# A change to a kernel

A Trainium2 kernel in raw Bass. Each change is traced through the code before it is run; then its result is given, and at the end why.

## The inputs

From the reference program:

~~~python
D_MODEL = 1024
BATCH = 1
SEQ = 512
DEPTH = 2
N_A_LAYERS = DEPTH // 2
N_B_LAYERS = DEPTH - N_A_LAYERS
HG_HEADS = 8
HG_DIM = D_MODEL // HG_HEADS
HG_CHUNK = 32
SW_Q_HEADS = 16
SW_KV_HEADS = 4
SW_HEAD_DIM = D_MODEL // SW_Q_HEADS
SW_GROUP = SW_Q_HEADS // SW_KV_HEADS
SW_WINDOW = 128
REL_BUCKETS = 32
REL_MAX_DIST = 128
FFN_DIM = 2816
CONV_WIDTH = 3
ALPHA = (2.0 * DEPTH) ** 0.25
BETA = (8.0 * DEPTH) ** -0.25
LN_EPS = 1e-5
RMS_EPS = 1e-6
DEPTH_2 = 1
HEAD_DIM = 64
MIX_WIDTH = D_MODEL
POOL_WIDTH = MIX_WIDTH // 4
POOL_GROUPS = 4
POOL_GROUP_DIM = POOL_WIDTH // POOL_GROUPS
POOL_WINDOWS = (2, 4, 8, 16)
FOX_WIDTH = MIX_WIDTH // 2
FOX_HEADS = FOX_WIDTH // HEAD_DIM
MEM_HEADS = 4
MEM_WIDTH = MEM_HEADS * HEAD_DIM
N_MEM = 256
Q_BLOCK = 128
EPS = 1e-6
SPLIT_SIZES = (POOL_WIDTH, POOL_WIDTH, FOX_WIDTH, FOX_WIDTH, FOX_WIDTH, FOX_HEADS, FOX_WIDTH, MEM_WIDTH, MEM_WIDTH)
IN_WIDTH = sum(SPLIT_SIZES)
_drawn_inputs = setup_inputs
def setup_inputs(seed=0):
    out = dict(first_inputs(seed))
    for name, value in second_inputs(seed + 1).items():
        if name != "x":
            out[name + "_2"] = value
    return out
def setup_inputs(seed=0):
    import zlib
    import numpy as np
    out = dict(_drawn_inputs(seed))
    spreads = {}
    factors = {'hgrn_lb_logits': 4.292,
     'hgrn_gnorm_w': 8.0,
     'swa_sinks': 8.0,
     'rel_bias': 4.137,
     'ffn_conv_b': 8.0,
     'norm_g_2': 6.59,
     'pool_scale_2': 8.0,
     'fox_q_g_2': 8.0,
     'fox_k_g_2': 8.0,
     'mem_norm_g_2': 8.0,
     'mem_q_g_2': 8.0,
     'mem_k_g_2': 8.0}
    for name, (base, spread) in spreads.items():
        noise = np.random.default_rng([zlib.crc32(name.encode()), seed]).standard_normal(out[name].shape)
        drawn = base * np.exp(spread * noise) if base else spread * noise
        out[name] = __import__('jax').numpy.asarray(drawn.astype(out[name].dtype))
    for name, factor in factors.items():
        out[name] = (out[name] * factor).astype(out[name].dtype)
    return out
~~~

## The kernel

This version passes the check below. Parts that the changes do not touch are left out, as marked.

~~~python
from contextlib import ExitStack
import numpy as np
import concourse.bass as bass
from concourse import mybir
F32 = mybir.dt.float32
F32R = mybir.dt.float32r
U32 = mybir.dt.uint32
ALU = mybir.AluOpType
ACT = mybir.ActivationFunctionType
AX_X = mybir.AxisListType.X
P = 128
D = 1024
KB = D // P
T = 512
TT = T // P
FFN = 2816
FB = FFN // P
DEPTH = 2
# ... lines 19 to 24 stand in the diff
LN_EPS = 1e-5
RMS_EPS = 1e-6
NEG = -1e30
TINY = 2.0 ** -64
SCALE = 64 ** -0.5
BUCKETS = 32
NUDGE = 48
POOL_WINDOWS = (2, 4, 8, 16)
N_HG = 0
N_HO = N_HG + 16
N_F0 = N_HO + 4
N_D0 = N_F0 + FB
N_KV = N_D0 + FB // 2
N_SO = N_KV + 6
N_F1 = N_SO + 4
N_D1 = N_F1 + FB
N_MEM = N_D1 + FB // 2
N_V = N_MEM + 2
N_QM = N_V + 2
N_FG = N_QM + 1
N_QK0 = N_FG + 1
N_GM = N_QK0 + 1
N_OUT = N_GM + 8
N_ALL = N_OUT + 4
PARAMS = [("lb", 16), ("gnorm", 1), ("conv_w", 264), ("conv_b", 88), ("mix_g", 16), ("mix_b", 16),
          ("ffn_g", 16), ("ffn_b", 16), ("norm_g", 8), ("mem_g", 8), ("pool_scale", 2),
          ("fox_qg", 1), ("fox_kg", 1), ("mem_qg", 1), ("mem_kg", 1), ("forget_b", 1)]
CONSTS = [("ident", P), ("mean", P), ("mean64", P), ("causal", P), ("carry", T), ("eps_ln", 1),
          ("eps_rms", 1), ("one", 1)]
def columns(table):
    at, out = 0, {}
    for name, n in table:
        out[name] = (at, at + n)
        at += n
    return out, at
PCOL, NPAR = columns(PARAMS)
CCOL, NCON = columns(CONSTS)
def build(nc, stream, x_t, mem_t, params, consts, masks, sinks, rel_in, w_pool, out):
    bias_rows = nc.dram_tensor("bias_rows", (P, SWH, 2 * P), F32).ap()
    forget_rows = nc.dram_tensor("forget_rows", (8, T), F32).ap()
    bias_toeplitz = bass.AP(bias_rows.tensor, P, [[SWH * 2 * P - 1, P], [2 * P, SWH], [1, P]])
    forget_bcast = [bass.AP(forget_rows.tensor, 2 * T * j, [[0, P], [T, 2], [1, T]]) for j in range(4)]
    sinks_bcast = bass.AP(sinks.tensor, 0, [[0, P], [1, SWH]])
    with ExitStack() as ctx:
        def sb(name, shape, dt=F32, scope=ctx):
            return scope.enter_context(nc.sbuf_tensor(name, shape, dt))
        def sem(name):
            return ctx.enter_context(nc.semaphore(name))
        SINK = sb("SINK", [P, SWH])
        LB = sb("LB", [P, 4, 8])
        SMALL = sb("SMALL", [P, 3, 3, 4])
        PAD = sb("PAD", [P, 1])
        with ExitStack() as s:
            KK1, BB1, QQ1 = (sb(n, [P, 2, T], F32, s) for n in ("KK1", "BB1", "QQ1"))
            VV1 = sb("VV1", [P, TT, 2 * P], F32, s)
        H = sb("H", [P, KB, T])
        AH = sb("AH", [P, KB, T], F32R)
        AL = sb("AL", [P, KB, T], F32R)
        RAW = [sb(f"RAW{s}", [P, 2048]) for s in range(2)]
        WH = [sb(f"WH{s}", [P, 2048], F32R) for s in range(2)]
        WL = [sb(f"WL{s}", [P, 2048], F32R) for s in range(2)]
        PAR = sb("PAR", [P, NPAR])
        CON = sb("CON", [P, NCON])
        with ExitStack() as s:
            SQH, RH = sb("SQH", [P, T], F32, s), sb("RH", [P, T], F32, s)
        with ExitStack() as s:
            MTA = sb("MTA", [P, 4, MEM], F32, s)
        MASK, SB = sb("MASK", [P, LEVELS - 1, P]), sb("SB", [P, 2, P])
        with ExitStack() as s:
# ... lines 94 to 125 left out
        with ExitStack() as s:
# ... lines 127 to 130 left out
            with ExitStack() as s1:
# ... lines 132 to 136 left out
                SS = sb("SS", [P, 2, TT, P], F32, s1)
# ... lines 138 to 208 left out
        bank = [ctx.enter_context(nc.psum_tensor(f"pair{i}", [P, 2, T], F32)) for i in range(4)]
        def bk(i):
            return bank[i // 2][:, i % 2]
# ... lines 212 to 230 left out
        level_shifted, level_exp, level_made, level_mm, level_picked = (
            sem(n) for n in ("level_shifted", "level_exp", "level_made", "level_mm", "level_picked"))
# ... lines 233 to 294 left out
        LN_LAST = (N_HO + 3, N_D0 + 10, N_SO + 3, N_D1 + 10)
        LN_AT = (range(8), DOWN_BANK, SO_BANK, DOWN_BANK)
        LN_PAIRS = ((2, 3, 1, 0), (0, 2, 3, 1), (0, 3, 2, 1), (0, 2, 3, 1))
        LN_SUMS = ((4, 5), (4, 5), (6, 7), (4, 5))
# ... lines 299 to 310 left out
        def _(sp):
# ... lines 312 to 327 left out
            def load_extra(n):
                i = EXTRAS.index(n)
# ... lines 330 to 375 left out
            sp.wait_ge(e_lo, 2 * EXTRAS.index(N_MEM + 1) + 2)
# ... lines 377 to 413 left out
        def _(pe):
            def three(out_, wh, wl, xh, xl, start, stop, shared=False):
                pe.matmul(out_, wh, xh, start=start, stop=False, skip_group_check=shared)
                pe.matmul(out_, wh, xl, start=False, stop=False, skip_group_check=shared)
                return pe.matmul(out_, wl, xh, start=False, stop=stop, skip_group_check=shared)
            def lo_ready(n, part, skip=None):
                if isinstance(n, int) and n in EXTRAS:
                    pe.wait_ge(e_lo, 2 * EXTRAS.index(n) + part // 2 + 1)
# ... lines 422 to 455 left out
            def row_chunk(n, slot, j, xh, xl, first, last, ms=range(8), at=range(8), skip=None):
                wh, wl = wrows(slot)
                for m in ms:
                    if m % 2 == 0:
                        lo_ready(n, m // 2, skip)
                    for k in range(2):
                        xk = bass.ds(2 * j + k, 1)
                        mm = three(bk(at[m]), wh[:, k, m * P:m * P + P], wl[:, k, m * P:m * P + P],
# ... lines 464 to 468 left out
            def last_rows(idx, xh, xl):
                at, last = LN_AT[idx], LN_LAST[idx]
                def block(n, half, m, done):
                    wh, wl = wrows(slot(n))
                    ts = cols_of(half)
                    for k in range(2):
                        row = 2 * (n - last + 1) + k
                        mm = three(bk(at[m])[:, ts], wh[:, k, m * P:m * P + P], wl[:, k, m * P:m * P + P],
# ... lines 477 to 499 left out
            def first_sums(idx, power):
                out_ = bk(LN_SUMS[idx][power])[:, cols_of(0)]
                if power:
                    pe.wait_ge(y2_added, 2 * idx + 1)
                else:
                    pe.wait_ge(y_ready, 8 * idx + 5)
                    pe.wait_ge(y_added, 2 * idx + 1)
                pe.matmul(out_, con["mean"], (SS2 if power else SY3)[:, 0, 0], start=True, stop=True).then_inc(y_summed, 1)
            def half_sums(idx):
                ts = cols_of(1)
                first, second = (bk(b)[:, ts] for b in LN_SUMS[idx])
                pe.wait_ge(y_ready, 8 * idx + 8)
                pe.wait_ge(y_added, 2 * idx + 2)
                for c in range(2):
                    pe.matmul(first, con["mean"], SY3[:, 1, c], start=c == 0, stop=False)
                p = LN_PAIRS[idx][3]
                for m in (2 * p, 2 * p + 1):
                    mm = pe.matmul(first, con["mean"], H[:, m, ts], start=False, stop=m % 2 == 1)
                mm.then_inc(y_summed, 1)
                pe.wait_ge(y2_added, 2 * idx + 2)
                for c in range(2):
                    pe.matmul(second, con["mean"], SS2[:, 1, c], start=c == 0, stop=False)
                pe.wait_ge(y_squared, 8 * idx + 8)
                for c in range(2):
                    mm = pe.matmul(second, con["mean"], SQ2[:, 1, 3, c], start=False, stop=c == 1)
                mm.then_inc(y_summed, 1)
            def next_chunks(idx):
                c0 = LN_LAST[idx] + 1
                ks = [2 * p + c for p in LN_PAIRS[idx] for c in range(2)]
                banks = {c0 + c: tuple(bk(2 * pair + m) for m in range(2)) for c, pair in enumerate(LN_NEXT[idx])}
                def part(n, half, places):
                    wh, wl = wcols(slot(n))
                    ts = cols_of(half)
                    for i in places:
                        k = ks[i]
                        if half == 0 and i % 2 == 0:
                            lo_ready(n, k // 2)
                        if (half, i) == (0, 0):
                            pe.wait_ge(y_ready, 8 * idx + 6 + n - c0)
                        if i < 2 or i % 2 == 0:
                            pe.wait_ge(a_ready, 8 + 10 * idx + 5 * half + LN_MADE[i])
                        for m in range(2):
                            mm = three(banks[n][m][:, ts], wh[:, k, m * P:m * P + P], wl[:, k, m * P:m * P + P],
                                       AH[:, k, ts], AL[:, k, ts], i == 0, i == KB - 1)
                    if half == 1 and i == KB - 1:
                        mm.then_inc(w_used, 1)
                for places in ((0, 1), (2, 3)):
                    part(c0, 0, places)
                    part(c0 + 1, 0, places)
                half_sums(idx)
                if idx == 1:
                    pe.wait_ge(m_added, 1)
                    pe.matmul(bk(6)[:, 0:MEM], con["mean"], MS[:, 0], start=True, stop=True).then_inc(m_summed, 1)
                part(c0, 0, range(4, 8))
                part(c0 + 1, 0, range(4, 8))
                for places in ((0, 1), (2, 3), range(4, 8)):
                    part(c0, 1, places)
                    part(c0 + 1, 1, places)
            def hgrn(it, last):
                kk, bb, qq, vv = KK[it % 2], BB[it % 2], QQ[it % 2], VV[it % 2]
                pair_a, pair_b = bank[2], bank[3]
                def level(lv):
                    out_ = pair_b if lv in (0, 3, 4, 6) else pair_a
                    if lv < LEVELS:
                        pe.wait_ge(level_made, 7 * it + lv + 1)
                    m = 64 >> lv
                    for h in range(2):
                        for c in range(TT):
                            cs = slice(c * P, c * P + P)
                            if lv < 2:
                                for b in range(0, P, 2 * m):
                                    early, late = (slice(c * P + b + x, c * P + b + x + m) for x in (0, m))
                                    mm = pe.matmul(out_[b:b + m, h, late], KT_[:, lv % 2, h, early], QT[:, lv % 2, h, late], start=True, stop=True)
# ... lines 573 to 579 stand in the diff
                    pe.wait_ge(level_picked, 8 * it + 1)
                    for h in range(2):
                        for c in range(TT - 1):
                            mm = pe.transpose(pair_b[:, h, c * P:c * P + P], KD[:, h, c * P:c * P + P], con["ident"])
                    mm.then_inc(kd_turned, 1)
                def chunk_states():
                    pe.wait_ge(kd_copied, it + 1)
                    pe.wait_ge(v_copied, it + 1)
                    pe.wait_ge(level_picked, 8 * it + 3)
                    for h in range(2):
                        for c in range(TT - 1):
                            mm = pe.matmul(pair_a[:, h, c * P:c * P + P], KD[:, h, c * P:c * P + P],
                                           vv[:, c, h * P:h * P + P], start=True, stop=True)
                    mm.then_inc(kv_mm, 1)
                def outputs():
                    pe.wait_ge(state_made, it + 1)
                    pe.wait_ge(level_picked, 8 * it + 8)
                    for h in range(2):
                        for c in range(TT):
                            cs = slice(c * P, c * P + P)
                            if c:
                                pe.matmul(pair_a[:, h, cs], ST[:, h, (c - 1) * P:c * P], QI[:, h, cs], start=True, stop=False)
                            mm = pe.matmul(pair_a[:, h, cs], vv[:, c, h * P:h * P + P], SS[:, h, c], start=c == 0, stop=True)
                    mm.then_inc(o_mm, 1)
                def sums():
                    pe.wait_ge(o_squared, it + 1)
                    for h in range(2):
                        mm = pe.matmul(pair_b[:, h], con["mean"], E1[:, h], start=True, stop=True)
                    mm.then_inc(o_summed, 1)
                def cols(n, banks, piece):
                    col_chunk(n, n % 2, banks, AH, AL, ks=(2 * piece, 2 * piece + 1))
                def gate(piece):
                    if piece == 0:
                        pe.wait_ge(q_made, it + 1)
                    cols(HG_G[it], (bk(0), bk(1)), piece)
                def forget(piece):
                    if piece == 0:
                        pe.wait_ge(v_copied, it + 1)
                    cols(HG_F[it + 1], (bk(2), bk(3)), piece)
                def query(piece):
                    if piece == 0:
                        pe.wait_ge(gate_made, it + 1)
                    cols(HG_Q[it + 1], (bk(0), bk(1)), piece)
                def value(piece):
                    if piece == 0:
                        pe.wait_ge(f_sig, it + 2)
                    values(it + 1, (piece,))
                def mixed(j, m):
                    if m == 0:
                        pe.wait_ge(gate_made, 4)
                    if m == 2:
                        pe.wait_ge(v_copied, 4)
                        pe.wait_ge(o_ready, 2 * j + 2)
                    row_chunk(N_HO + j, (N_HO + j) % 2, j, OH, OL, j == 0, False, ms=(m,))
                gate(0)
                if it:
                    pe.wait_ge(o_rstd, it)
                else:
                    pe.wait_ge(rows_made, 1)
                level(0)
                gate(1)
                if it:
                    pe.wait_ge(o_free, it)
                level(1)
                gate(2)
                turn_kd()
                if not last:
                    gate(3)
                pe.wait_ge(level_picked, 8 * it + 2)
                level(2)
                if last:
                    gate(3)
                else:
                    forget(0)
                pe.wait_ge(kd_copied, it + 1)
                level(3)
                if not last:
                    forget(1)
# ... lines 658 to 670 stand in the diff
                    mixed(0, 0)
                else:
                    query(0)
                pe.wait_ge(level_picked, 8 * it + 5)
                level(6)
                if last:
# ... lines 677 to 684 stand in the diff
                    sums()
                    mixed(1, 3)
                    mixed(1, 0)
                    mixed(1, 1)
                else:
                    query(2)
                    query(3)
                    outputs()
                    value(0)
                    value(1)
                    sums()
                    value(2)
                    value(3)
            def values(it, ts):
                n = HG_V[it]
                outs = [bk(2 + i // 2)[:, 256 * (i % 2):256 * (i % 2) + 256] for i in range(TT)]
                tok_chunk(n, n % 2, outs, 0, 256, AH, AL, ts=ts)
            pe.wait_ge(zeros_made, 1)
            for _ in range(WARM):
                pe.matmul(bk(6)[:, 0:T // 2], SS[:, 0, 0], SS[:, 1, 0:2], start=True, stop=True)
            col_chunk(HG_F[0], 0, (bk(2), bk(3)), AH, AL, ready=(a_ready, 0))
            pe.wait_ge(rel_loaded, 32)
            pe.matmul(bk(7)[0:SWH, 0:2 * P], REL[:, 0:SWH], REL[:, SWH:SWH + 2 * P], start=True, stop=True).then_inc(rel_mm, 1)
            col_chunk(HG_Q[0], 1, (bk(0), bk(1)), AH, AL)
            pe.wait_ge(f_sig, 1)
            values(0, (0, 1, 2, 3))
            pe.wait_ge(consts_in, 48)
            for it in range(4):
                hgrn(it, it == 3)
            def mix_rest():
                pe.wait_ge(o_rstd, 4)
                pe.wait_ge(o_free, 4)
                for j in range(2):
                    pe.wait_ge(o_ready, 2 * j + 2)
                    row_chunk(N_HO + j, (N_HO + j) % 2, j, OH, OL, j == 0, False, ms=range(4, 8))
                last_rows(0, OHN, OLN)
            def ffn(layer, n_in, n_down):
                s0, skip = slot(n_in + 2), extras_before(n_in + 2)
                def pair(j, wait=True):
                    n = n_in + 2 * j
                    if wait:
                        pe.wait_ge(u_read, FB * layer + 2 * j - 1)
                    col_chunk(n, s0, (bk(0), bk(1)), AH, AL, skip=skip)
                    pe.wait_ge(u_read, FB * layer + 2 * j)
                    col_chunk(n + 1, 1 - s0, (bk(2), bk(3)), AH, AL, skip=skip)
                pair(1, wait=False)
                with pe.Fori(2, FB // 2) as j:
                    pair(j)
                s1 = slot(n_down)
                def down(j, s):
                    pe.wait_ge(g_ready, 11 * layer + j + 1)
                    row_chunk(n_down + j, s, j, GH, GL, False, False, at=DOWN_BANK, skip=skip)
                pe.wait_ge(g_ready, 11 * layer + 1)
                row_chunk(n_down, s1, 0, GH, GL, True, False, ms=range(4), at=DOWN_BANK)
                pe.wait_ge(u_read, FB * (layer + 1))
                row_chunk(n_down, s1, 0, GH, GL, True, False, ms=range(4, 8), at=DOWN_BANK)
                with pe.Fori(0, 4) as i:
                    down(2 * i + 1, 1 - s1)
                    down(2 * i + 2, s1)
                pe.wait_ge(g_ready, 11 * layer + 11)
                last_rows(1 + 2 * layer, GHN, GLN)
            mix_rest()
            next_chunks(0)
            ffn(0, N_F0, N_D0)
            next_chunks(1)
            def sw_half(c, piece, m):
                if (piece, m) == (0, 0):
                    pe.wait_ge(qb_copied, c)
# ... lines 753 to 768 left out
            def sw_mixed(j, ms):
                row_chunk(N_SO + j, slot(N_SO + j), j, OH, OL, j == 0, False, ms=ms, at=SO_BANK)
# ... lines 771 to 926 left out
            def turn(i):
# ... lines 928 to 930 left out
                for x in range(2):
                    for at in range(0, w, P):
                        mm = pe.transpose(bk(2 + x)[:, at:at + P], PL2[:, i % 3, x, at:at + P], con["ident"])
# ... lines 934 to 953 left out
            def mixed_out(j, ms):
                row_chunk(N_OUT + j, slot(N_OUT + j), OUT_PAIR[j], OH, OL, j == 0, j == 3, ms=ms, at=OUT_BANK)
# ... lines 956 to 1038 left out
        def _(act):
# ... lines 1040 to 1049 left out
            def split_extra(n):
                i, w = EXTRAS.index(n), slot(n)
# ... lines 1052 to 1074 left out
            def rstd(out_, in_, scale, eps):
                act.activation(out_, in_, ACT.Ln, bias=eps, scale=scale)
                act.drain()
                return act.activation(out_, out_, ACT.Exp, scale=-0.5)
            def split_hg(n):
                split_next(n)
            def forget(it):
                act.preload_act_table_set("sigmoid_and_others")
                if it >= 2:
                    act.wait_ge(o_ready, 2 * it - 2)
                act.wait_ge(w_used, HG_F[it] + 1)
                act.activation(E1[:, :, :], bank[1][:, :, :], ACT.Sigmoid).then_inc(f_sig, 1)
                act.preload_act_table_set("natural_log_exp_and_others")
                split_hg(HG_F[it])
                act.wait_ge(fg_made, it + 1)
                act.activation(E1[:, :, :], E1[:, :, :], ACT.Ln).then_inc(lf_made, 1)
            def query(it):
                act.preload_act_table_set("silu_and_others")
                if it >= 2:
                    act.wait_ge(level_picked, 8 * it - 8)
                act.wait_ge(w_used, HG_Q[it] + 1)
                act.activation(QQ[it % 2][:, :, :], bank[0][:, :, :], ACT.Silu).then_inc(q_made, 1)
                act.preload_act_table_set("natural_log_exp_and_others")
            def gate(it):
# ... lines 1099 to 1102 left out
                act.activation(E2[:, :, :], bank[0][:, :, :], ACT.Silu).then_inc(gate_made, 1)
                act.preload_act_table_set("natural_log_exp_and_others")
            def value(it):
# ... lines 1106 to 1108 left out
                act.activation(VV[it % 2][:, :, :].rearrange("p (a b) c -> p a (b c)", a=2), bank[1][:, :, :], ACT.Copy).then_inc(v_copied, 1)
                split_hg(HG_V[it])
            def expo(it, lv):
                act.wait_ge(level_shifted, 7 * it + lv + 1)
                act.activation(DD[:, lv % 2], DD[:, lv % 2], ACT.Exp).then_inc(level_exp, 1)
# ... lines 1114 to 1121 left out
            def hgrn(it, last):
# ... lines 1123 to 1125 left out
                act.activation(KD[:, :, 0:3 * P], bank[3][:, :, 0:3 * P], ACT.Copy).then_inc(kd_copied, 1)
# ... lines 1127 to 1132 left out
                else:
# ... lines 1134 to 1137 left out
                    forget(it + 1)
# ... lines 1139 to 1147 left out
                act.activation(E1[:, :, :], bank[2][:, :, :], ACT.Square).then_inc(o_squared, 1)
                act.wait_ge(o_summed, it + 1)
                rstd(E1[:, :, :], bank[3][:, :, :], float(D // P), con["eps_rms"]).then_inc(o_rstd, 1)
                if not last:
                    value(it + 1)
            forget(0)
# ... lines 1154 to 1173 left out
            def layer_norm(idx, g, b, load=None):
# ... lines 1175 to 1211 left out
                if idx == 3:
# ... lines 1213 to 1225 left out
                    act.activation(SQH[:, :].rearrange("p (t c) -> p t c", t=2), bank[0][:, :, 0:MEM], ACT.Square).then_inc(n_squared, 1)
# ... lines 1227 to 1329 left out
            def sw_query(c):
                pair = bank[1] if c == 0 else bank[3]
# ... lines 1332 to 1334 left out
            act.activation(KT[:, :, :], bank[0][:, :, :], ACT.Copy).then_inc(k_copied, 1)
# ... lines 1336 to 1341 left out
            act.activation(VT[:, :, :].rearrange("p (a b) c -> p a (b c)", a=2), bank[3][:, :, :], ACT.Copy).then_inc(v_copied_sw, 1)
# ... lines 1343 to 1391 left out
            act.activation(VF[:, 0:2], bank[2][:, :, :], ACT.Copy).then_inc(fox_v, 1)
            split_next(N_V)
            act.wait_ge(w_used, N_V + 2)
            act.activation(VF[:, 2:4], bank[3][:, :, :], ACT.Copy).then_inc(fox_v, 1)
# ... lines 1396 to 1416 left out
            for u in range(20):
# ... lines 1418 to 1427 left out
                act.activation(PT2[:, u % 2, :, 0:w], bank[1][:, :, 0:w], ACT.Copy).then_inc(pt_ready, 1)
                if u == 0:
                    head_rstd(4, 5)
                if u == 1:
                    act.preload_act_table_set("silu_and_others")
                    act.wait_ge(w_used, N_GM + 1)
                    act.activation(SG[:, 0:2], bank[3][:, :, :], ACT.Silu).then_inc(sg_made, 1)
# ... lines 1435 to 1462 left out
        def _(dve):
# ... lines 1464 to 1466 left out
                dve.wait_ge(first_hi, q + 1)
                dve.tensor_tensor(WL[0][:, part], RAW[0][:, part], WH[0][:, part].bitcast(F32), ALU.subtract).then_inc(first_lo, 1)
                for m in ks:
                    dve.wait_ge(x_high, m + 1)
                    dve.tensor_tensor(AL[:, m], H[:, m], AH[:, m].bitcast(F32), ALU.subtract).then_inc(a_ready, 1)
            def split_lo(n):
                if n in BY_DVE:
                    dve.wait_ge(w_hi, hi_done(n))
                    raw, wh, wl = RAW[n % 2][:, :], WH[n % 2][:, :], WL[n % 2][:, :]
                    if n >= N_HO:
                        raw, wh, wl = (a.rearrange("p (k c) -> p k c", k=2) for a in (raw, wh, wl))
                    for half in range(2):
                        part = (slice(None), slice(None), slice(512 * half, 512 * half + 512)) if n >= N_HO else (slice(None), slice(1024 * half, 1024 * half + 1024))
                        dve.tensor_tensor(wl[part], raw[part], wh[part].bitcast(F32), ALU.subtract).then_inc(hg_lo, 1)
            dve.wait_ge(par_in, 16)
            lb = par["lb"].rearrange("p (l h) -> p l h", l=2)
            dve.tensor_tensor(LB[:, 0], lb[:, 0], lb[:, 1], ALU.max)
            dve.drain()
            for i in range(2):
                ins = dve.tensor_tensor(LB[:, 2 + i], lb[:, i], LB[:, 0], ALU.subtract)
            ins.then_inc(lb_shifted, 1)
            dve.memset(SB[:, :, :], 0.0)
            split_lo(HG_Q[0])
            dve.memset(QT[:, :, :, :], 0.0)
            dve.memset(KT_[:, :, :, :], 0.0)
            dve.wait_ge(lb_exp, 1)
            dve.tensor_tensor(LB[:, 1], LB[:, 2], LB[:, 3], ALU.add)
            dve.drain()
            dve.reciprocal(LB[:, 1], LB[:, 1])
            dve.drain()
            dve.tensor_tensor(LB[:, 0], LB[:, 2], LB[:, 1], ALU.mult)
            dve.drain()
            dve.tensor_scalar(LB[:, 1], LB[:, 0], -1.0, 1.0, ALU.mult, ALU.add)
            dve.wait_ge(consts_in, 48)
            dve.wait_ge(rel_mm, 1)
            dve.tensor_copy(ROWS[:, :], bk(7)[0:SWH, 0:2 * P]).then_inc(rows_made, 1)
            dve.drain()
            def forget(it):
                dve.wait_ge(f_sig, it + 1)
                for h in range(2):
                    col = slice(2 * it + h, 2 * it + h + 1)
                    dve.tensor_scalar(E1[:, h], E1[:, h], LB[:, 1, col], LB[:, 0, col], ALU.mult, ALU.add)
                dve.drain()
                dve.tensor_scalar(KK[it % 2][:, :, :], E1[:, :, :], -1.0, 1.0, ALU.mult, ALU.add)
                dve.drain()
                dve.tensor_scalar(E1[:, :, :], E1[:, :, :], TINY, None, ALU.max).then_inc(fg_made, 1)
            def scan(it):
                dve.wait_ge(lf_made, it + 1)
                for h in range(2):
                    ins = dve.tensor_tensor_scan(BB[it % 2][:, h], con["carry"], E1[:, h], 0.0, ALU.mult, ALU.add)
                ins.then_inc(b_made, 1)
                dve.drain()
            def shift(it, lv):
                m = 64 >> lv
                b4, d4 = halves(BB[it % 2][:, :, :], m), halves(DD[:, lv % 2], m)
                mid = b4[:, :, 0, m - 1:m].broadcast_to([P, 2 * T // (2 * m), m])
                dve.tensor_tensor(d4[:, :, 1], b4[:, :, 1], mid, ALU.subtract)
                dve.tensor_tensor(d4[:, :, 0], mid, b4[:, :, 0], ALU.subtract).then_inc(level_shifted, 1)
            def scale_qk(it, lv):
                m = 64 >> lv
                if lv == 0:
                    dve.wait_ge(q_made, it + 1)
                dve.wait_ge(level_exp, 7 * it + lv + 1)
                d4, s = halves(DD[:, lv % 2], m), lv % 2
                dve.tensor_tensor(halves(QT[:, s], m)[:, :, 1], halves(QQ[it % 2][:, :, :], m)[:, :, 1], d4[:, :, 1], ALU.mult)
                dve.tensor_tensor(halves(KT_[:, s], m)[:, :, 0], halves(KK[it % 2][:, :, :], m)[:, :, 0], d4[:, :, 0],
                                  ALU.mult).then_inc(level_made, 1)
                dve.drain()
# ... lines 1535 to 1541 stand in the diff
                    late = "p h (c b d m) -> p (h c) b d m"
                    sums = bank[b][:, :, :].rearrange(late, c=TT, d=2, m=m)[:, :, :, 1]
                    kept = SS[:, :, :, :].rearrange("p h c (b d m) -> p (h c) b d m", d=2, m=m)[:, :, :, 1]
                    for x in range(64 // m):
                        keys = slice(2 * m * x, 2 * m * x + m)
# ... lines 1547 to 1557 stand in the diff
                ins.then_inc(level_picked, 1)
            def key_shift(it):
                b4 = BB[it % 2][:, :, :].rearrange("p h (c t) -> p (h c) t", t=P)
                dve.tensor_tensor(KD[:, :, :].rearrange("p h (c t) -> p (h c) t", t=P),
                                  b4[:, :, P - 1:P].broadcast_to([P, 8, P]), b4, ALU.subtract).then_inc(kd_shifted, 1)
            def states(it):
                dve.wait_ge(kv_mm, it + 1)
                dve.tensor_copy(ST[:, :, 0:P], bank[2][:, :, 0:P])
                for c in range(1, TT - 1):
                    dve.drain()
                    for h in range(2):
                        ins = dve.scalar_tensor_tensor(ST[:, h, c * P:c * P + P], ST[:, h, (c - 1) * P:c * P],
                                                       EB[:, h, c * P + P - 1:c * P + P], bank[2][:, h, c * P:c * P + P],
                                                       ALU.mult, ALU.add)
                ins.then_inc(state_made, 1)
            def normalise(it):
                dve.wait_ge(o_rstd, it + 1)
                dve.tensor_tensor(E1[:, :, :], bank[2][:, :, :], E1[:, :, :], ALU.mult).then_inc(o_free, 1)
                dve.drain()
                dve.wait_ge(gate_made, it + 1)
                dve.scalar_tensor_tensor(E1[:, :, :], E1[:, :, :], par["gnorm"], E2[:, :, :], ALU.mult, ALU.mult)
                dve.drain()
                oh, ol = (OH, OL) if it < 2 else (OHN, OLN)
                r = 2 * (it % 2)
                dve.tensor_copy(oh[:, r:r + 2], E1[:, :, :])
                dve.drain()
                for h in range(2):
                    dve.tensor_tensor(ol[:, r + h], E1[:, h], oh[:, r + h].bitcast(F32), ALU.subtract).then_inc(o_ready, 1)
            def query_decay(it):
                dve.wait_ge(eb_exp, it + 1)
                if it:
                    dve.wait_ge(o_mm, it)
                dve.tensor_tensor(QI[:, :, :], QQ[it % 2][:, :, :], EB[:, :, :], ALU.mult)
            def key_decay(it):
                dve.wait_ge(kd_exp, it + 1)
                dve.tensor_tensor(KD[:, :, :], KD[:, :, :], KK[it % 2][:, :, :], ALU.mult).then_inc(kd_made, 1)
            def hgrn(it, last):
                pick(it, 0)
                if it == 0:
                    query_decay(0)
                    key_decay(0)
                split_lo(HG_F[it + 1] if not last else N_HO)
                shift(it, 3)
                scale_qk(it, 2)
                pick(it, 1)
                shift(it, 4)
                scale_qk(it, 3)
                pick(it, 2)
                shift(it, 5)
                scale_qk(it, 4)
                pick(it, 3)
# ... lines 1609 to 1621 stand in the diff
                pick(it, 5)
                if not last:
                    split_lo(HG_V[it + 1])
                    scan(it + 1)
# ... lines 1626 to 1632 stand in the diff
                    shift(it + 1, 1)
                    key_shift(it + 1)
                    scale_qk(it + 1, 0)
                    split_lo(HG_G[it + 1])
                    scale_qk(it + 1, 1)
                    shift(it + 1, 2)
                    key_decay(it + 1)
                    query_decay(it + 1)
                if it == 0:
                    dve.wait_ge(rows_stored, 16)
                normalise(it)
                dve.drain()
            forget(0)
            split_lo(HG_V[0])
            scan(0)
            shift(0, 0)
            shift(0, 1)
            key_shift(0)
            split_lo(HG_G[0])
            scale_qk(0, 0)
            shift(0, 2)
            scale_qk(0, 1)
            for it in range(4):
                hgrn(it, it == 3)
            def extra_low(n):
                i, w = EXTRAS.index(n), slot(n)
                dve.wait_ge(e_hi, i + 1)
                for half in range(2):
                    part = slice(1024 * half, 1024 * half + 1024)
                    dve.tensor_tensor(WL[w][:, part], RAW[w][:, part], WH[w][:, part].bitcast(F32),
                                      ALU.subtract).then_inc(e_lo, 1)
            def layer_norm(idx):
                at, pairs = LN_AT[idx], LN_PAIRS[idx]
                def block_of(i, half):
                    p = pairs[i]
                    return H[:, 2 * p:2 * p + 2, cols_of(half)]
                def both(ap):
                    return ap.unsqueeze(1).broadcast_to([P, 2, T // 2])
                def add(half, i):
                    if (half, i) == (1, 3):
                        dve.wait_ge(w_used, LN_LAST[idx] + 1)
                    else:
                        dve.wait_ge(r_done, 7 * idx + 4 * half + i + 1)
                    if idx == 0 and (half, i) == (0, 0):
                        dve.wait_ge(x_back, 48)
                    y = block_of(i, half)
                    dve.scalar_tensor_tensor(y, y, ALPHA, bank[at[2 * pairs[i]] // 2][:, :, cols_of(half)],
                                             ALU.mult, ALU.add).then_inc(y_ready, 1)
                def block_sum(half, i):
                    dve.drain()
                    ins = dve.tensor_tensor(SY3[:, half], block_of(0, half) if i == 1 else SY3[:, half], block_of(i, half), ALU.add)
                    if half and i == 2:
                        ins.then_inc(y_added, 1)
                def square_sum(half, i):
                    dve.wait_ge(y_squared, 8 * idx + 4 * half + i + 1)
                    dve.drain()
                    ins = dve.tensor_tensor(SS2[:, half], SQ2[:, half, 0] if i == 1 else SS2[:, half], SQ2[:, half, i], ALU.add)
                    if half and i == 2:
                        ins.then_inc(y2_added, 1)
                def fold(both_, done):
                    dve.drain()
                    dve.tensor_tensor(both_[:, 0, 0], both_[:, 0, 0], both_[:, 0, 1], ALU.add).then_inc(done, 1)
                def variance(half):
                    ts = cols_of(half)
                    mean, second = (bk(b)[:, ts] for b in LN_SUMS[idx])
                    dve.wait_ge(y_summed, 4 * idx + 2 * half + 1)
                    dve.tensor_copy(MEAN[:, ts], mean)
                    dve.drain()
# ... lines 1701 to 1813 left out
            def ffn(layer, n_in, first):
                def conv(out_, src, ab, j):
                    for c in range(2):
                        blk = bass.ds(2 * j + c, 1)
                        tap = [CONVW[:, layer, t, ab, blk] for t in range(3)]
                        dve.tensor_scalar(out_[:, c], src[:, c], tap[2], CONVB[:, layer, ab, blk], ALU.mult, ALU.add)
                    for d in (1, 2):
                        dve.drain()
                        for c in range(2):
                            blk = bass.ds(2 * j + c, 1)
                            ins = dve.scalar_tensor_tensor(out_[:, c, d:T], src[:, c, 0:T - d], CONVW[:, layer, 2 - d, ab, blk],
                                                           out_[:, c, d:T], ALU.mult, ALU.add)
                    return ins
                def unit(j, pair_a, pair_b, gh=GH, gl=GL, row=0):
                    dve.drain()
                    dve.wait_ge(w_used, n_in + 1 + 2 * j)
                    conv(CA, bank[pair_a], 0, j).then_inc(u_read, 1)
# ... lines 1831 to 1833 left out
                    conv(CA, bank[pair_b], 1, j).then_inc(u_read, 1)
# ... lines 1835 to 1861 left out
            def sw_logits(i):
                _, b, tiles = SW_UNITS[i]
                both = PL[:, i % 3, :, 0:P].rearrange("p (x t) s -> p x t s", t=2)
                scores = bank[0][:, :, :].rearrange("p x (t k s) -> p (x t) k s", t=2, k=2)
# ... lines 1866 to 1932 left out
            for x in range(2):
                ins = dve.scalar_tensor_tensor(KM[:, x], bank[0][:, x, 0:MEM], par["mem_kg"], RH[:, x * MEM:x * MEM + MEM], ALU.mult, ALU.mult)
            ins.then_inc(n_made, 1)
            def head_norm(i, b, gain, out_):
                dve.wait_ge(n_rstd, i + 1)
                dve.scalar_tensor_tensor(out_, bk(b), gain, RH[:, :], ALU.mult, ALU.mult).then_inc(n_made, 1)
# ... lines 1939 to 1983 left out
            def logits(i):
# ... lines 1985 to 1992 left out
                if kind == "mem":
                    dve.tensor_scalar(rows, bank[0][:, :, :], SCALE, None, ALU.mult).then_inc(r_taken, 1)
# ... lines 1995 to 1997 left out
                else:
                    if tiles[0] == 0:
                        dve.wait_ge(f_bcast[b % 2], 16 * (b // 2 + 1))
                    dve.scalar_tensor_tensor(rows, bank[0][:, :, 0:w], SCALE, FBC[:, b % 2, :, 0:w], ALU.mult, ALU.subtract).then_inc(r_taken, 1)
# ... lines 2002 to 2028 left out
            for i in range(20):
# ... lines 2030 to 2046 left out
                if i in (11, 12, 14):
                    pool_sums((11, 12, 14).index(i))
# ... lines 2049 to 2074 left out
def constants():
# ... lines 2076 to 2091 left out
    masks = np.zeros((P, LEVELS - 1, P), np.float32)
    s, t = i[:, None] % BLK, i[None, :] % BLK
    for lv in range(2, LEVELS):
        m = 64 >> lv
        masks[:, lv - 2] = (s // (2 * m) == t // (2 * m)) & (s % (2 * m) < m) & (t % (2 * m) >= m)
    masks[:, LEVELS - 2] = s == t
# ... lines 2098 to 2104 left out
def kernel(**inputs):
# ... lines 2106 to 2111 left out
    q_, f_, i_, g_ = 0, 1024, 2048, 3072
    order = [(f_, 0), (q_, 0), (i_, 0)]
    for hp in range(3):
        order += [(g_, hp), (f_, hp + 1), (q_, hp + 1), (i_, hp + 1)]
# ... lines 2116 to 2178 left out
~~~

## The check

Each version is built for the chip and then run in the instruction-level simulator with its race detector on. The run must end, and the outputs must be finite and agree with the reference within bounds. A version can fail by a data race, a semaphore race, a deadlock, NaN or inf, wrong values, a read of memory that it has not written, or a refusal by the build. The simulator fills memory that was never written with NaN and refuses most reads of bytes that still belong to an earlier tile.

## Change 1, to the kernel above

~~~diff
--- before.py
+++ after.py
@@ -19,6 +19,8 @@
 HEADS = 8
 LEVELS = 7
 BLK = 32
+LV_MM = (0, 1, 2, 3, 7, 4, 5, 6)
+LV_AT = (0, 0, 0, 0, 0, 0, 0, 384)
 SWH = 16
 MEM = 256
 ALPHA = (2.0 * DEPTH) ** 0.25
@@ -573,7 +575,8 @@
                             else:
                                 k_, q_ = (KT_[:, lv % 2, h, cs], QT[:, lv % 2, h, cs]) if lv < LEVELS else (kk[:, h, cs], qq[:, h, cs])
                                 for b in range(0, P, BLK):
-                                    mm = pe.matmul(out_[b:b + BLK, h, c * BLK:c * BLK + BLK], k_[:, b:b + BLK], q_[:, b:b + BLK], start=True, stop=True)
+                                    at = LV_AT[lv] + c * BLK
+                                mm = pe.matmul(out_[b:b + BLK, h, at:at + BLK], k_[:, b:b + BLK], q_[:, b:b + BLK], start=True, stop=True)
                     mm.then_inc(level_mm, 1)
                 def turn_kd():
                     pe.wait_ge(kd_made, it + 1)
@@ -658,13 +661,15 @@
                 chunk_states()
                 if last:
                     mixed(0, 2)
+                else:
+                    forget(2)
+                level(7)
+                if last:
                     mixed(0, 3)
                 else:
-                    forget(2)
+                    forget(3)
                 pe.wait_ge(level_picked, 8 * it + 4)
                 level(4)
-                if not last:
-                    forget(3)
                 pe.wait_ge(state_made, it + 1)
                 level(5)
                 if last:
@@ -677,8 +682,6 @@
                     mixed(0, 1)
                 else:
                     query(1)
-                pe.wait_ge(level_picked, 8 * it + 6)
-                level(7)
                 if last:
                     outputs()
                     mixed(1, 2)
@@ -1535,7 +1538,7 @@
             def pick(it, lv):
                 b = 3 if lv in (0, 3, 4, 6) else 2
                 dve.drain()
-                dve.wait_ge(level_mm, 8 * it + lv + 1)
+                dve.wait_ge(level_mm, 8 * it + 1 + LV_MM.index(lv))
                 dve.memset(PAD[:, :], 0.0)
                 m = 64 >> lv
                 if lv < 2:
@@ -1547,11 +1550,11 @@
                         ins = dve.tensor_copy(kept[keys, :, x], sums[keys, :, x])
                 else:
                     mask = MASK[:, lv - 2].bitcast(U32).unsqueeze(1).broadcast_to([P, 2, P])
-                    sums, kept = bank[b][:, :, 0:P], SB[:, :, :]
+                    sums, kept = bank[b][:, :, LV_AT[lv]:LV_AT[lv] + P], SB[:, :, :]
                     if lv < LEVELS:
                         mask, sums, kept = (a.rearrange("p h (b d m) -> p h b d m", d=2, m=m)[:, :, :, 1] for a in (mask, sums, kept))
                     ins = dve.copy_predicated(kept, mask, sums)
-                if lv == LEVELS:
+                if lv == LEVELS - 1:
                     dve.drain()
                     for x in range(0, P, BLK):
                         ins = dve.tensor_copy(SS[x:x + BLK, :, :, x:x + BLK], SB[x:x + BLK].rearrange("p h (c t) -> p h c t", c=TT))
@@ -1609,13 +1612,10 @@
                 states(it)
                 if not last:
                     split_lo(HG_Q[it + 1])
-                if last:
-                    scale_qk(it, 5)
-                    shift(it, 6)
-                else:
-                    shift(it, 6)
-                    scale_qk(it, 5)
+                shift(it, 6)
+                scale_qk(it, 5)
                 pick(it, 4)
+                pick(it, 7)
                 scale_qk(it, 6)
                 if not last:
                     forget(it + 1)
@@ -1626,7 +1626,6 @@
                 pick(it, 6)
                 if not last:
                     shift(it + 1, 0)
-                pick(it, 7)
                 if last:
                     split_lo(N_HO + 1)
                 else:
~~~

### Trace

1. Hunks, in order.
 - Constants: adds `LV_MM = (0, 1, 2, 3, 7, 4, 5, 6)` and `LV_AT`, which is 0 for levels 0 to 6 and 384 for level 7.
 - PE `level`: output columns become `at:at + BLK`, and the body of `for b in range(0, P, BLK)` changes. Touches banks 4 to 7 and `level_mm`.
 - PE `hgrn`: `level(7)` moves to after `chunk_states()` and `forget(2)` or `mixed(0, 2)`; `forget(3)` moves before `level(4)`.
 - PE `hgrn`: the old `level(7)` and its wait for `level_picked` 8*it+6 are removed.
 - DVE `pick`: waits for `level_mm` at `8 * it + 1 + LV_MM.index(lv)`.
 - DVE `pick`: reads columns from `LV_AT[lv]`, and the copy of `SB` into `SS` moves to level 6.
 - DVE `hgrn`: one order for `shift(it, 6)` and `scale_qk(it, 5)`; `pick(it, 7)` follows `pick(it, 4)`, and the old `pick(it, 7)` is removed.

2. Constants against issue order. PE issues levels 0, 1, 2, 3, 7, 4, 5, 6 and each increments `level_mm` once. In iteration 0 the counts are 1, 2, 3, 4, 5, 6, 7, 8. `LV_MM.index(7)` is 4, so pick 7 waits for 5. `LV_MM.index(4)` is 5, so pick 4 waits for 6. `LV_MM.index(6)` is 7, so pick 6 waits for 8. In iteration 3 the same values sit on a base of 24. Pick 4 comes before pick 7 in DVE order and needs the larger count, which does no harm. The semaphore numbering holds.

3. The matmul loop. The new text is `for b in range(0, P, BLK):` with only `at = LV_AT[lv] + c * BLK` at the deeper indent. `mm = pe.matmul(out_[b:b + BLK, h, at:at + BLK], ...)` stands at the indent of the `for`. Does the matmul still run four times per chunk? By hand for lv=2, h=0, c=0: b takes 0, 32, 64, 96 and each trip only sets at=0. The loop ends with b=96, and one matmul then writes `out_[96:128, 0, 0:32]`. For c=1 it writes `out_[96:128, 0, 32:64]`; for c=3, `out_[96:128, 0, 96:128]`. The same happens for h=1. That is 8 matmuls instead of 32, all on partitions 96 to 127. `mm` is bound, so the increment is still issued and nothing stalls. Levels 2 to 7 no longer write partitions 0 to 95. The question is what those partitions hold when they are read.

4. The reader at level 2, iteration 0. `pick(0, 2)` takes b = 2 and `sums, kept = bank[b][:, :, LV_AT[lv]:LV_AT[lv] + P], SB[:, :, :]`. With m=16 it keeps the d=1 columns, so it reads columns 16 to 31, 48 to 63, 80 to 95 and 112 to 127 of both banks on all 128 partitions. `masks[:, lv - 2]` is true where s and t (both modulo 32) share a 32 block, s % 32 < 16 and t % 32 >= 16. Partitions 32 to 47 are therefore selected in every one of these columns.

5. Who wrote `bank[2]`, partitions 32 to 63, before that?
 - The warm-up writes `bk(6)`, and the rel product writes `bk(7)[0:SWH, ...]`.
 - `col_chunk(HG_F[0], 0, (bk(2), bk(3)), ...)`, `values(0, ...)` and `forget` use banks 2 and 3. `HG_Q[0]` and `gate` use banks 0 and 1.
 - Level 0 goes to pair_b, as does `turn_kd`.
 - Level 1 goes to pair_a with m=32 and b in (0, 64), so it writes partitions 0:32 and 64:96 only.
 - Level 2 now writes 96:128 only.
 - `chunk_states` writes pair_a on all partitions, but it waits for `level_picked` 8*it+3, hence for pick 2 itself.
 - `bank` is opened as four fresh PSUM tensors, and DMA and GpSimd cannot reach PSUM (the Trainium skill, PSUM page).
 Partitions 32 to 63 of banks 4 and 5 are thus unwritten at `pick(0, 2)`, and the simulator holds NaN there.

6. Does the NaN survive? `dve.copy_predicated(kept, mask, sums)` moves it into `SB` on partitions 32 to 47. Could a later pick replace it? The masks of levels 3 to 7 select finer pairs or the diagonal, so entries with s in 0..15 and t in 16..31 belong to level 2 alone. At level 6, `dve.tensor_copy(SS[x:x + BLK, :, :, x:x + BLK], SB[x:x + BLK]...)` with x=32 puts it into `SS`. `outputs()` multiplies `vv` by `SS[:, h, c]`, and contraction over partitions spreads it into `pair_a`. It then passes through `Square`, `sums()` and `normalise`. `pe.wait_ge(level_picked, 8 * it + 8)` guarantees that every pick is in by then. No schedule avoids it.

7. Other places: level 3 reads `bank[3]` columns 0:128. `turn_kd` has written all partitions of columns 0:384, so partitions 0 to 95 hold turned keys: finite but wrong values. Those would spoil the result as well, later than pick 2.

8. Moved `level(7)`: it writes pair_a columns 384:512, while `chunk_states` writes 0:384, so the bytes are disjoint. The earlier reader of columns 384:512 is pick 1, covered by the wait for 8*it+3. `states` may read columns 0:384 of the same banks while level 7 writes them, since `kv_mm` is raised before level 7. The PSUM page calls this a collision when bank and quadrant match, disjoint columns included. It is possible on the schedule, but it can only happen after chunk_states, which follows pick 2. For level 5, `state_made` comes after the states reads, and its columns 0:128 do not meet level 7's.

9. Removed wait 8*it+6: it protected the old `level(7)` in pair_a. `outputs()` keeps its own wait for 8*it+8, which covers picks 5, 6 and 7. `level(6)` waits for 8*it+5; the fifth pick is now pick 4, which is the last reader of pair_b columns. That closes.

10. DVE order: `shift(it, 6)` writes `DD[:, 0]` after `scale_qk(it, 4)` has read it, with drains between. `scale_qk(it, 5)` writes slot 1 after pick 3 has waited for level 3. `scale_qk(it, 6)` writes slot 0 after pick 4 has waited for level 4. The ACT body of `hgrn` is partly left out, but `expo` waits for `level_shifted` and no cycle shows. `level(7)` reads `kk` and `qq`, both ready since level 0 was made.

11. Weighing. The certain and earliest fault is the matmul outside the block loop. In iteration 0 `pick(0, 2)` takes partitions 32 to 47 of banks 4 and 5, which nothing has written, and NaN enters `SB`, `SS` and the outputs. The possible bank collision at level 7 and the stale values of level 3 come later. Since unwritten memory reads as NaN, the expected report is a NaN; a report naming the unwritten read is the nearest alternative.

Verdict before the run: it produces NaN or inf (chance of passing: 2 in 100).

### Result

The version read memory that it had not written, or went out of bounds.

~~~text
RuntimeError: Attempt to read data for psum tensor pair2 (id: 3) accessed memory that's partially uninitialized
~~~

## Trying a fix

Steps 3 to 5 found this fault. The message's `pair2` is `bank[2]`, banks 4 and 5; its partitions 32 to 63 are unwritten when `pick(0, 2)` reads, since `mm` left the `b` loop. "Partially uninitialized" fits the partitions that were written; id 3 is the tensor's own number.

~~~diff
--- before.py
+++ after.py
@@ -577,5 +577,5 @@
                                 for b in range(0, P, BLK):
                                     at = LV_AT[lv] + c * BLK
-                                mm = pe.matmul(out_[b:b + BLK, h, at:at + BLK], k_[:, b:b + BLK], q_[:, b:b + BLK], start=True, stop=True)
+                                    mm = pe.matmul(out_[b:b + BLK, h, at:at + BLK], k_[:, b:b + BLK], q_[:, b:b + BLK], start=True, stop=True)
                     mm.then_inc(level_mm, 1)
                 def turn_kd():
~~~

With the matmul back inside the loop, each of levels 2 to 7 issues 32 matmuls and writes all four blocks of 32 partitions, so every pick reads written bytes. The `level_mm` counts stay the same. Level 7's columns 384 to 511 miss the columns of `states` and level 5. What remains is a bank collision, if the check reports disjoint columns, or a fault in left-out lines of the Scalar engine. Chance of passing: 88 in 100.

The patched version failed with a data race.

~~~text
PsumBankConflict: PSUM bank conflict (core 0): DVE READ(pair2) and the earlier PE WRITE(pair2) both use PSUM bank 4, partitions 0-31, and nothing orders them: the earlier instruction is PE instruction #383 and engine DVE is only synchronized with PE instructions through #370. Two engines may not access one 2048-byte PSUM bank within the same 32-partition quadrant at the same time, reads included and whether or not their bytes overlap (here partitions 0-31 on PE and 0-127 on DVE): the bank is one single-ported RAM per partition and the hardware does not arbitrate. On trn2 the NEFF runs to completion and NRT reports TRAINIUM_NC_ERROR_TYPE_PSUM_COLLISION (NRT_EXEC_COMPLETED_WITH_ERR, code 1004), a colliding read can return corrupted data and a colliding Activation or DVE write is mostly dropped; measured for every pairing of a PE write, an Activation read or write and a DVE read or write in one block, clean across quadrants and across banks. Order the two with a semaphore wait, or put them on different banks. (neuron-cc's scheduler fences such pairs, in a pass concourse does not run; Ti
~~~

### A second try, on top of the first

The first fault is gone; another that it hid now shows. `pair2` bank 4 is `pair_a`, h=0. Counting back from PE #383, `forget(2)` issues 12 matmuls, #371 to #382, so #370 is the last of `chunk_states`, whose `kv_mm` DVE awaited, and #383 is level 7's first, on partitions 0-31. The read is in `states`, on partitions 0-127. Columns 384 to 511 are apart but the bank is shared, and the moved `level(7)` waits for nothing that follows `states`. Pick 7 and level 5 have the same slip in `pair_a`. A wait for `state_made` would mend only the first. Level 7 in `pair_b`, after pick 3, beside level 4, mends both; `level(6)` must then await pick 7, the sixth. The message ends cut at "Ti".

~~~diff
--- before.py
+++ after.py
@@ -562,5 +562,5 @@
                 pair_a, pair_b = bank[2], bank[3]
                 def level(lv):
-                    out_ = pair_b if lv in (0, 3, 4, 6) else pair_a
+                    out_ = pair_b if lv in (0, 3, 4, 6, 7) else pair_a
                     if lv < LEVELS:
                         pe.wait_ge(level_made, 7 * it + lv + 1)
@@ -664,5 +664,4 @@
                 else:
                     forget(2)
-                level(7)
                 if last:
                     mixed(0, 3)
@@ -670,4 +669,5 @@
                     forget(3)
                 pe.wait_ge(level_picked, 8 * it + 4)
+                level(7)
                 level(4)
                 pe.wait_ge(state_made, it + 1)
@@ -677,5 +677,5 @@
                 else:
                     query(0)
-                pe.wait_ge(level_picked, 8 * it + 5)
+                pe.wait_ge(level_picked, 8 * it + 6)
                 level(6)
                 if last:
@@ -1537,5 +1537,5 @@
                 dve.drain()
             def pick(it, lv):
-                b = 3 if lv in (0, 3, 4, 6) else 2
+                b = 3 if lv in (0, 3, 4, 6, 7) else 2
                 dve.drain()
                 dve.wait_ge(level_mm, 8 * it + 1 + LV_MM.index(lv))
~~~

While `states` reads `pair_a`, levels 7 and 4 write `pair_b`; while picks 4 and 7 read `pair_b`, level 5 writes `pair_a`. Pick 4 waits for six levels, so level 7 is complete by then, and level 6 follows pick 7. Issue order and `LV_MM` stay as they are, and columns 384 to 511 keep level 7 apart from level 4. The remaining risk is the left-out Scalar engine order. Chance of passing: 89 in 100.

The patched version passed the check.

The run confirms the order of levels 4, 5, 6 and 7 against the DVE reads; it was not run on a chip. The second patch removes the reported collision with `states` and the one between pick 7 and level 5. Level 7 now waits for pick 3, which comes before `states` on the DVE, so it can still run beside `states`, in other banks. No run left out only the raised wait before `level(6)`, and none tried the wait for `state_made` alone, so what each would report is read from the code. "`forget(2)` issues 12 matmuls" rests on the left-out body of `col_chunk`, though the message's numbers fit it.

## Why change 1 failed

The first fault is decided by the check's refusal of a read of memory that was not written, which stops the run before a NaN can travel. Before the change the matmul stood inside the loop over `b`, so each of levels 2 to 7 filled all four blocks.

The second is decided by the rule of the Trainium skill's PSUM page: two engines must be ordered by bank and quadrant, whichever bytes they touch. Before the change the old `level(7)` came after the waits for `state_made` and for pick 5, so `states` had read by then, and `outputs()` waited for pick 7.

A chip would be harmed by the first fault as well: by the same page a bank keeps what earlier work left. The masks select such stale partitions, so they reach `SB`, `SS` and the outputs.

The trace in hindsight. The forecast was wrong in the form of failure, though its cause was right: steps 3 to 5 found the loop and `pick(0, 2)`. Step 11, "the expected report is a NaN", is false: the read itself is refused.

Step 8 is right that level 7 can collide with `states`; the second run reported it once the loop was mended. The step is false where it clears level 5 because "its columns 0:128 do not meet level 7's". After `state_made`, `level(5)` may write banks 4 and 5 while `pick(it, 7)` reads columns 384 to 511. No run reported that pair. The patched version has neither collision, since level 7 is in `pair_b`. Step 10 rested partly on left-out ACT lines.

To carry over. When an edit adds a line to a nested loop, recount how many instructions the loop issues and which partitions they cover, and compare that with the next read. When a PSUM matmul moves, check other engines by bank and quadrant, since disjoint columns do not separate them.
